# A change to a kernel

A Trainium2 kernel in raw Bass. Each change is traced through the code before it is run; then its result is given, and at the end why.

## The inputs

From the reference program:

~~~python
D_MODEL = 1024
BATCH = 1
SEQ = 512
DEPTH = 1
DEC_BATCH = 8
DEC_SEQ = 1
PAST_LEN = 1024
PAGE_SIZE = 128
LRU_WIDTH = D_MODEL // 2
LRU_BLOCKS = 8
LRU_BLOCK = LRU_WIDTH // LRU_BLOCKS
CONV_WIDTH = 4
LRU_C = 8.0
N_HEADS = 8
N_KV_HEADS = 2
HEAD_DIM = 64
Q_PER_KV = N_HEADS // N_KV_HEADS
ATTN_WIDTH = N_HEADS * HEAD_DIM
KV_WIDTH = N_KV_HEADS * HEAD_DIM
WINDOW = 128
BLOCK = 128
MIX_WIDTH = LRU_WIDTH + ATTN_WIDTH
IN_WIDTH = 2 * LRU_WIDTH + ATTN_WIDTH + 2 * KV_WIDTH
SPLITS = (LRU_WIDTH, 2 * LRU_WIDTH, 2 * LRU_WIDTH + ATTN_WIDTH, 2 * LRU_WIDTH + ATTN_WIDTH + KV_WIDTH)
N_GROUPS = 4
EXPERTS_PER_GROUP = 8
N_EXPERTS = N_GROUPS * EXPERTS_PER_GROUP
TOP_K = 2
D_EXPERT = D_MODEL // 4
DEEPNORM_ALPHA = (2.0 * DEPTH) ** 0.25
DEEPNORM_BETA = (8.0 * DEPTH) ** -0.25
LN_EPS = 1e-5
RMS_EPS = 1e-6
kernel_name = 'hymba_rglru_swa_sink_hier_moe_deepnorm_step'
~~~

The reference program's inputs, by name, type and shape:

~~~text
x_prompt: float32 [1, 512, 1024]
x_sample: float32 [8, 1, 1024]
c_prompt: float32 [1, 1024]
c_sample: float32 [8, 1024]
state_conv: float32 [1, 8, 3, 512]
state_h: float32 [1, 8, 512]
cache_k: float32 [1, 8, 128, 2, 64]
cache_v: float32 [1, 8, 128, 2, 64]
w_ada: float32 [1, 1024, 6144]
b_ada: float32 [1, 6144]
w_in: float32 [1, 1024, 1792]
conv_w: float32 [1, 4, 512]
conv_b: float32 [1, 512]
w_rg_a: float32 [1, 8, 64, 64]
b_rg_a: float32 [1, 8, 64]
w_rg_x: float32 [1, 8, 64, 64]
b_rg_x: float32 [1, 8, 64]
lru_lambda: float32 [1, 512]
sinks: float32 [1, 8]
g_lru: float32 [1, 512]
g_attn: float32 [1, 512]
w_out: float32 [1, 1024, 1024]
ln1_g: float32 [1, 1024]
ln1_b: float32 [1, 1024]
w_group: float32 [1, 1024, 4]
b_group: float32 [1, 4]
w_router: float32 [1, 4, 1024, 8]
b_router: float32 [1, 4, 8]
w_gate: float32 [1, 32, 1024, 256]
w_up: float32 [1, 32, 1024, 256]
w_down: float32 [1, 32, 256, 1024]
ln2_g: float32 [1, 1024]
ln2_b: float32 [1, 1024]
~~~

## The kernel

This version passes the check below. Parts that the changes do not touch are left out, as marked.

~~~python
import concourse.bass as bass
from concourse import mybir
from contextlib import ExitStack
F32 = mybir.dt.float32
BF16 = mybir.dt.bfloat16
I32 = mybir.dt.int32
U32 = mybir.dt.uint32
ALU = mybir.AluOpType
ACT = mybir.ActivationFunctionType
AX = mybir.AxisListType
P = 128
D = 1024
KD = D // P
T = 512
NS = 8
NT = T + NS
TT = T // P
HALF = 256
NC = NS + 1
W = 512
# ... lines 21 to 25 left out
G = NH // NKV
WIN = 128
NG, EPG, NE = 4, 8, 32
# ... lines 29 to 36 stand in the diff
SCALE = HD ** -0.5
NEG = -1e30
NOWHERE = 1 << 20
# ... lines 40 to 43 left out
def build(nc, A, O):
    ctx = ExitStack()
    with ctx:
        base = (nc.sbuf_base + 63) // 64 * 64
        size = {"x": 20480, "h": 16640, "y": 16640, "w": 32768, "m": 20480, "r": 98304}
        at, here = {}, base
# ... lines 50 to 53 left out
        def place(name, shape, off, dt=F32):
            return nc.alloc_sbuf_tensor_at(name, shape, dt, offset=off)
        def row(name, shape, region, off, dt=F32):
            return place(name, shape, at[region] + off, dt)
        def small(name, shape, dt=F32):
            n = 1
            for s in shape[1:]:
                n *= s
            n *= 2 if dt == BF16 else 4
            t = place(name, shape, small_at[0], dt)
            small_at[0] += (n + 31) // 32 * 32
            assert small_at[0] <= nc.sbuf_usable_end, small_at
            return t
# ... lines 67 to 80 left out
        X = row("X", [P, 2, D], "w", 0)
        XT = row("XT", [P, 2, KD, P], "w", 8192)
        silu_g = row("silu_g", [P, DE], "w", 16384)
        z = row("z", [P, DE], "w", 17408)
        zT = row("zT", [P, 2, P], "w", 18432)
        yo = row("yo", [P, 2, D], "w", 19456)
# ... lines 87 to 97 left out
        mod = row("mod", [P, 5, D], "m", 0)
        sq = row("sq", [P, 2 * FW, NT], "h", 0)
        smod = row("smod", [NS, 4, D], "h", 0)
        ada = row("ada", [P, 4, 2048], "r", 0)
# ... lines 102 to 110 stand in the diff
        qT = row("qT", [P, FW, NT], "r", 71744)
        kTz = row("kTz", [P, NKV, 2, T], "r", 57344)
        vtok = row("vtok", [P, TT, P], "r", 65536)
        kvT = row("kvT", [P, 2, NT], "r", 67584)
        PT = row("PT", [P, 2, NKV, G * P], "r", 80064)
        Pm = [row("P0", [P, NH, 2 * P], "r", 88256), row("P1", [P, NH, 2 * P], "h", 4 * NT * 4)]
        u = row("u", [P, 2, D], "r", 73728)
        h2 = row("h2", [P, 2, D], "r", 81920)
        h2T = row("h2T", [P, KD, P], "r", 90112)
        wr = row("wr", [P, KD, NG + NE], "r", 94208)
        LGT = row("LGT", [NG + NE, P], "r", 95360)
        lg = row("lg", [P, NG + NE], "r", 95872)
# ... lines 123 to 131 stand in the diff
        ident = small("ident", [P, P])
        mask = small("mask", [P, 2, P])
        tri = small("tri", [P, P], BF16)
        ones_bf = small("ones_bf", [P, P], BF16)
        ones = small("ones", [P, 32])
        iota_e = small("iota_e", [P, NE])
        iota_g = small("iota_g", [P, NE])
        iota_i = small("iota_i", [P, 2, NE], I32)
        pair_id = small("pair_id", [P, TT + 1, 2, 2], I32)
# ... lines 141 to 163 left out
        ei = small("ei", [P, 8], U32)
        rt = small("rt", [P, 16])
        gexp = small("gexp", [P, NG])
# ... lines 167 to 183 stand in the diff
        ada_in = [sem(f"ada_in{i}") for i in range(4)]
# ... lines 185 to 192 stand in the diff
        small_ps, small_ready = sem("small_ps"), sem("small_ready")
        ada_used, m_ready, m_stored = sem("ada_used"), sem("m_ready"), sem("m_stored")
        mT_ps, mT_ready = sem("mT_ps"), sem("mT_ready")
        h_v, h_a = sem("h_v"), sem("h_a")
        win_ps, zin_ready = sem("win_ps"), sem("zin_ready")
        xc_ready, gate_ps, gate_tanh, decay_ready = sem("xc_ready"), sem("gate_ps"), sem("gate_tanh"), sem("decay_ready")
        bnorm_ready, broot_ready, lru_done, gelu_ready = sem("bnorm_ready"), sem("broot_ready"), sem("lru_done"), sem("gelu_ready")
        sp_exp, sp_x, ylru = sem("sp_exp"), sem("sp_x"), sem("ylru")
        kv_ready, q_ready = sem("kv_ready"), sem("q_ready")
        vt_ps, vt_ready, tail_ps, tail_ready = sem("vt_ps"), sem("vt_ready"), sem("tail_ps"), sem("tail_ready")
        kcT_ps, kcT_ready, qz_ready, ss_ps = sem("kcT_ps"), sem("kcT_ready"), sem("qz_ready"), sem("ss_ps")
        snb_ready, sexp_done, sP_ready, sPT_ps, sPT_ready, sO_ps, sO_stored = (sem(n) for n in (
            "snb_ready", "sexp_done", "sP_ready", "sPT_ps", "sPT_ready", "sO_ps", "sO_stored"))
        S_ps, S_masked, nb_ready, exp_done, rden_ready, P_ready = (sem(n) for n in (
            "S_ps", "S_masked", "nb_ready", "exp_done", "rden_ready", "P_ready"))
        PT_ps, PT_ready, O_ps, O_stored = (sem(n) for n in ("PT_ps", "PT_ready", "O_ps", "O_stored"))
        sq_ready, ss_sum_ps, ms_ready, rs_ready, rsT_ps, rT_ready = (sem(n) for n in (
            "sq_ready", "ss_sum_ps", "ms_ready", "rs_ready", "rsT_ps", "rT_ready"))
        wout_scaled, L_ps, A_ps, L_ready, A_used = (sem(n) for n in (
            "wout_scaled", "L_ps", "A_ps", "L_ready", "A_used"))
        var_ready, std_ready, norm_ready, xhat_ready, x1_ready, h2_ready = (sem(n) for n in (
            "var_ready", "std_ready", "norm_ready", "xhat_ready", "x1_ready", "h2_ready"))
        h2_stored = [sem("h2_stored0"), sem("h2_stored1")]
        h2T_ps, h2T_v, h2T_a, lgT_ps, lgT_ready, lg_ps = (sem(n) for n in (
# ... lines 217 to 224 stand in the diff
        y_out = [sem("y_out0"), sem("y_out1")]
        experts_done, yy_in, out_ready, out_done = sem("experts_done"), [sem(f"yy_in{i}") for i in range(TT + 1)], sem("out_ready"), [sem("out_done0"), sem("out_done1")]
        f_used, xhat2_ready = sem("f_used"), sem("xhat2_ready")
        state_done, cache_done = sem("state_done"), sem("cache_done")
        dve_step, act_step, pool_step = sem("dve_step"), sem("act_step"), sem("pool_step")
        ORDER = [0, 1, 2, 3, 8, 9, 10, 11, 12, 13, 4, 5, 6, 7]
        WCH = [0, 1, 4, 5, 6, 2, 3]
# ... lines 232 to 239 stand in the diff
        wg_d = A["w_gate"][0].rearrange("e (p k) f -> e p k f", k=KD)
        wu_d = A["w_up"][0].rearrange("e (p k) f -> e p k f", k=KD)
        wd_d = A["w_down"][0].rearrange("e (p k) d -> e p k d", k=2)
        @block.sync
        def _(sp):
# ... lines 245 to 253 left out
            wi = pair_rows(A["w_in"][0])
            for n, c in enumerate(WCH):
                if n >= 3:
                    sp.wait_ge(win_ps, 4 * (n - 2))
                sp.dma_start(win[:, n % 3, :, :], wi[:, :, c * 256:(c + 1) * 256]).then_inc(win_in[n % 3], 16)
# ... lines 259 to 268 stand in the diff
                for g in range(4):
                    c0 = r * 2048 + g * 512
                    sp.dma_start(md[:, c0:c0 + 512], m_sb[32 * g:32 * g + NC, r, :]).then_inc(m_stored, 16)
            sp.wait_ge(ylru, FW)
            sp.wait_ge(m_stored, 16 * 8)
# ... lines 274 to 280 stand in the diff
            for n, i in enumerate((2, 4, 3)):
                sp.dma_start(mod[:, n, :], m_dram[NS:NC, i, :].broadcast_to((P, D))).then_inc(mod_in, 16)
            sp.dma_start(mod[:, 3, :], A["ln1_g"].broadcast_to((P, D))).then_inc(mod_in, 16)
            sp.dma_start(mod[:, 4, :], A["ln1_b"].broadcast_to((P, D))).then_inc(mod_in, 16)
# ... lines 285 to 287 left out
            sp.wait_ge(O_stored, 2 * TT)
            sp.dma_start(wr[:, :, 0:NG], pair_rows(A["w_group"][0])).then_inc(wr_in, 16)
# ... lines 290 to 322 stand in the diff
                    sp.dma_start(yy[0:n, t, c, :], y_dram[c * NT + t * P:c * NT + t * P + n, :]).then_inc(yy_in[t], 16)
            yp = O[0][0].rearrange("(t p) d -> t p d", p=P)
            for t, n in TILES:
# ... lines 326 to 331 left out
        def _(pool):
            steps = [0]
            def link(ins):
                steps[0] += 1
                ins.then_inc(pool_step, 1)
                pool.wait_ge(pool_step, steps[0])
            def step(ins):
                steps[0] += 1
                ins.then_inc(pool_step, 1)
            step(pool.memset(ident[:, :], 0.0))
            step(pool.memset(cT[:, :, :], 0.0))
            step(pool.memset(b_row[:, :, :], 0.0))
            step(pool.memset(mask[:, :, :], 0.0))
            step(pool.memset(ones[:, :], 1.0))
            step(pool.memset(ones_bf[:, :], 1.0))
# ... lines 347 to 359 stand in the diff
            pool.affine_select(out=ident[:, :], in_=ident[:, :], compare_op=ALU.not_equal, fill=1.0, base=0,
                               pattern=[[-1, P]], channel_multiplier=1).then_inc(consts, 1)
            step(pool.affine_select(out=mask[:, 0, :], in_=mask[:, 0, :], compare_op=ALU.is_ge, fill=NEG, base=0,
                                    pattern=[[1, P]], channel_multiplier=-1))
            step(pool.affine_select(out=mask[:, 1, :], in_=mask[:, 1, :], compare_op=ALU.is_ge, fill=NEG, base=0,
                                    pattern=[[-1, P]], channel_multiplier=1))
            step(pool.affine_select(out=tri[:, :], in_=tri[:, :], compare_op=ALU.is_gt, fill=0.0, base=0,
                                    pattern=[[1, P]], channel_multiplier=-1))
            link(pool.affine_select(out=bsel[:, :, :], in_=bsel[:, :, :], compare_op=ALU.is_ge, fill=0.0, base=0,
                                    pattern=[[P, 2], [-32, NS]], channel_multiplier=1))
# ... lines 370 to 375 stand in the diff
            for j in range(4):
                pool.dma_start(b_row[32 * j:32 * j + NC, :, :],
                               A["b_ada"].rearrange("a (r j n) -> a r j n", r=3, j=4)[:, :, j, :].broadcast_to((NC, 3, 512))).then_inc(brow_in, 16)
# ... lines 379 to 384 left out
            for j in range(KD, 3 * KD):
                pool.wait_ge(ada_used, j - 3)
                pool.dma_start(ada[:, j % 4, :], wa[:, j % KD, (j // KD) * 2048:(j // KD + 1) * 2048]).then_inc(ada2_in[j % 4], 16)
                if j == 2 * KD:
                    pool.wait_ge(tab_init, 16)
# ... lines 390 to 413 left out
            pool.wait_ge(tab_init, 16)
            def scatter(t, n):
# ... lines 416 to 422 stand in the diff
                link(pool.tensor_tensor(u[0:n, t % 2, :], u[0:n, t % 2, :], mod[0:n, 3, :], ALU.mult))
# ... lines 424 to 447 stand in the diff
            def scatter_y(par_, n):
                outputs = counted(n + 1)
                pool.wait_ge(y_v, outputs)
                pool.wait_ge(y_a, outputs)
# ... lines 452 to 491 stand in the diff
                if t >= 2:
                    pool.wait_ge(out_done[t % 2], 16 * (t // 2))
                pool.tensor_tensor(yout[0:n, t % 2, :], ff[0:n, t % 2, :], mod[0:n, 4, :], ALU.add).then_inc(out_ready, 1)
        @block.scalar
        def _(act):
            steps = [0]
            def link(ins):
                steps[0] += 1
                ins.then_inc(act_step, 1)
                act.wait_ge(act_step, steps[0])
            act.dma_start(prm[0:16, :], A["conv_w"][0].rearrange("k (f p) -> (k f) p", p=P)).then_inc(small_in, 16)
            for n, a in enumerate(("conv_b", "b_rg_a", "b_rg_x", "lru_lambda", "g_lru", "g_attn")):
                v = A[a][0]
                v = v.rearrange("(f n) e -> f (n e)", n=2) if a in ("b_rg_a", "b_rg_x") else v.rearrange("(f p) -> f p", p=P)
                act.dma_start(prm[16 + 4 * n:20 + 4 * n, :], v).then_inc(small_in, 16)
            act.dma_start(stt_in[0:24, :], A["state_conv"][0].rearrange("b k n -> (b k) n")).then_inc(small_in, 16)
            act.dma_start(stt_in[24:32, :], A["state_h"][0]).then_inc(small_in, 16)
            act.dma_start(sinks8[:, 0, :], A["sinks"].broadcast_to((P, NH))).then_inc(small_in, 16)
# ... lines 510 to 515 left out
            act.dma_start(brt[NG:NG + NE, :], A["b_router"][0].rearrange("g (e a) -> (g e) a", a=1)).then_inc(kv_in, 16)
# ... lines 517 to 545 left out
            for q, f in enumerate(ORDER):
                b0 = (q % 2) * 2
                if q < FW:
# ... lines 549 to 554 left out
                    act.activation(xb[:, q % 2, S0 + CW - 1:CONV:CW], B[b0 + 1][:, T - HALF:NT - HALF], ACT.Copy).then_inc(zin_ready, 1)
# ... lines 556 to 559 left out
                elif q < GELU_AT:
                    if q == K_AT:
                        act.wait_ge(kz_zero, 2)
                        act.wait_ge(tab_init, 16)
# ... lines 564 to 599 left out
            def evacuate_PT(b):
                first = pt_count(b)
                kbs = (0, 1) if b else (1,)
                for n, (kb, kv) in enumerate((kb, kv) for kb in kbs for kv in range(NKV)):
                    act.wait_ge(PT_ps, first + n + 1)
# ... lines 605 to 634 left out
            def after(t, n):
# ... lines 636 to 640 left out
                act.activation(gexp[0:n, :], lg8[0:n, 0:NG], ACT.Exp, bias=rt[0:n, 0:1], accum_out=rt[0:n, 2:3]).then_inc(top_exp, 1)
                act.activation(rt[0:n, 3:4], rt[0:n, 1:2], ACT.Exp).then_inc(top_exp, 1)
            act.wait_ge(rT_ready, 3)
            for i in range(TT + 2):
# ... lines 645 to 647 left out
                if i >= 1:
                    after(*TILES[i - 1])
            def pair(n, par_):
                act.wait_ge(XT_ps, 2 * n + 2)
                act.activation(XT[:, par_, 4:8, :], B[1][:, :].rearrange("p (k m) -> p k m", m=P), ACT.Copy).then_inc(XT_a, 1)
                act.wait_ge(gu_ps, n + 1)
                act.activation(silu_g[:, :], B[2 + par_][:, 0:DE], ACT.Silu).then_inc(silu_done, 1)
# ... lines 655 to 687 stand in the diff
            for t, n in TILES:
                act.wait_ge(yy_in[t], 32)
                act.activation(yy[0:n, t, 0, :], yy[0:n, t, 0, :], ACT.Copy, scale=wt[0:n, t, 0:1]).then_inc(f_used, 1)
                if t >= 1:
                    std2(*TILES[t - 1])
            std2(*TILES[TT])
        @block.vector
        def _(dve):
            steps = [0]
            def link(ins):
                steps[0] += 1
                ins.then_inc(dve_step, 1)
                dve.wait_ge(dve_step, steps[0])
            def step(ins):
                steps[0] += 1
                ins.then_inc(dve_step, 1)
            def settle():
                dve.wait_ge(dve_step, steps[0])
# ... lines 706 to 712 left out
            dve.tensor_copy(hT[:, :, T:NT], B[6][:, 0:KD * NS].rearrange("p (k b) -> p k b", b=NS)).then_inc(xT_v, 1)
# ... lines 714 to 739 left out
            def modulation(r):
# ... lines 741 to 745 left out
                for p0 in range(plus[0], plus[1], 64):
                    dve.tensor_scalar(m_sb[p0:p0 + 64, r, :], m_sb[p0:p0 + 64, r, :], 1.0, None, ALU.add).then_inc(m_ready, 1)
# ... lines 748 to 760 left out
            for k in range(0, KD, 2):
                dve.tensor_scalar(hT[:, k, 0:T], hT[:, k, 0:T], mT[:, 1, k, NS:NC], mT[:, 0, k, NS:NC], ALU.mult, ALU.add).then_inc(h_v, 1)
# ... lines 763 to 885 left out
            dve.tensor_scalar(rs[:, :], B[4][:, 0:264], 1.0 / W, RMS_EPS, ALU.mult, ALU.add).then_inc(ms_ready, 1)
# ... lines 887 to 895 left out
            def layer_norm_stats(src, n, i):
# ... lines 897 to 900 left out
                dve.tensor_scalar(st1[0:n, 0:1], mv[0:n, 1:2], LN_EPS, None, ALU.add).then_inc(var_ready, 1)
# ... lines 902 to 905 left out
            def residual(t, n):
# ... lines 907 to 909 left out
                for c in range(2):
                    src = B[2 + c][:, :] if t < TT else B[0][64 + 32 * c:64 + 32 * c + n, :]
                    dve.scalar_tensor_tensor(out=u[0:n, t % 2, c * 512:(c + 1) * 512], in0=src, scalar=rT[0:n, t, 1:2],
                                             in1=u[0:n, t % 2, c * 512:(c + 1) * 512], op0=ALU.mult, op1=ALU.add).then_inc(A_used, 1)
# ... lines 914 to 918 left out
            def modulate2(t, n):
# ... lines 920 to 926 left out
                dve.tensor_tensor(h2[0:n, t % 2, :], h2[0:n, t % 2, :], shift, ALU.add).then_inc(h2_ready, 1)
            def routing(t, n):
# ... lines 929 to 931 left out
                dve.tensor_scalar(LGT[:, 0:n], B[6][0:NG + NE, 0:n], brt[:, 0:1], None, ALU.add).then_inc(lgT_ready, 1)
# ... lines 933 to 943 left out
                dve.tensor_tensor(rt[0:n, 1:2], e8[0:n, 1:2], e8[0:n, 0:1], ALU.subtract).then_inc(top_ready, 1)
# ... lines 945 to 948 left out
                dve.tensor_tensor(hot[0:n, t, :], oh[0:n, 0, :], oh[0:n, 1, :], ALU.add).then_inc(hot_ready, 1)
                dve.wait_ge(top_exp, 2 * (t + 1))
                link(dve.tensor_scalar(rt[0:n, 8:9], rt[0:n, 3:4], 1.0, rt[0:n, 2:3], ALU.add, ALU.mult))
                link(dve.reciprocal(wt[0:n, t, 0:1], rt[0:n, 8:9]))
                step(dve.tensor_tensor(wt[0:n, t, 1:2], wt[0:n, t, 0:1], rt[0:n, 3:4], ALU.mult))
                dve.wait_ge(rank_ps, t + 1)
# ... lines 955 to 965 stand in the diff
                    dve.wait_ge(smod_in, 64)
                if i <= TT:
                    residual(*TILES[i])
                if i >= 1:
                    routing(*TILES[i - 1])
# ... lines 971 to 978 stand in the diff
                dve.wait_ge(silu_done, n + 1)
                if not peeled:
# ... lines 981 to 1008 stand in the diff
                dve.wait_ge(f_used, t + 1)
                f = yy[0:n, t, 0, :]
                link(dve.scalar_tensor_tensor(out=f, in0=yy[0:n, t, 1, :], scalar=wt[0:n, t, 1:2], in1=f, op0=ALU.mult, op1=ALU.add))
                link(dve.tensor_tensor(f, f, gate, ALU.mult))
                link(dve.scalar_tensor_tensor(out=f, in0=x_tok[0:n, t, :], scalar=ALPHA, in1=f, op0=ALU.mult, op1=ALU.add))
# ... lines 1014 to 1020 left out
        def _(pe):
# ... lines 1022 to 1073 left out
            def project_in(q):
# ... lines 1075 to 1078 left out
                col = (ORDER[q] % 2) * P
# ... lines 1080 to 1149 left out
            def weigh(b):
                first = pt_count(b)
# ... lines 1152 to 1224 left out
            def route(t, n):
# ... lines 1226 to 1246 left out
                pe.transpose(B[6][0:n, 256:256 + NG + NE], LGT[:, 0:n], ident[0:NG + NE, 0:NG + NE]).then_inc(lg_ps, 1)
# ... lines 1248 to 1254 left out
                pe.matmul(B[7][0:n, 0:NE], tri[0:n, 0:n], hot[0:n, t, :], start=(t == 0), stop=True).then_inc(rank_ps, 1)
            for i in range(TT + 2):
                if i <= TT:
                    project_out(*TILES[i])
                if i >= 1:
                    route(*TILES[i - 1])
# ... lines 1261 to 1268 stand in the diff
                for k in range(KD):
# ... lines 1270 to 1310 stand in the diff
        "ln2_g", "ln2_b"]
_OUTS = [(1, T, D), (NS, 1, D), (1, 1, CW - 1, W), (1, 1, W), (1, 1, WIN, NKV, HD), (1, 1, WIN, NKV, HD),
         (1, NS, CW - 1, W), (1, NS, W), (1, NS, WIN, NKV, HD), (1, NS, WIN, NKV, HD)]
def kernel(**inputs):
# ... lines 1315 to 1319 left out
    for name in _INS:
        a = np.ascontiguousarray(inputs[name])
        arrays[f"in_{name}"] = a
        A[name] = nc.dram_tensor(f"in_{name}", a.shape, mybir.dt.from_np(a.dtype), kind="ExternalInput").ap()
# ... lines 1324 to 1328 left out
~~~

## The check

Each version is built for the chip and then run in the instruction-level simulator with its race detector on. The run must end, and the outputs must be finite and agree with the reference within bounds. A version can fail by a data race, a semaphore race, a deadlock, NaN or inf, wrong values, a read of memory that it has not written, or a refusal by the build. The simulator fills memory that was never written with NaN and refuses most reads of bytes that still belong to an earlier tile.

## Change 1, to the kernel above

~~~diff
--- before.py
+++ after.py
@@ -29,8 +29,12 @@
 DE = 256
 CAP = 64
 NPAIR = NE // 2
-ROUNDS = (NT + CAP - 1) // CAP
-SLOTS = NE * CAP
+ROWS = (NT + CAP - 1) // CAP * CAP
+MAXSTEP = (2 * NT + (CAP - 1) * NPAIR) // CAP
+TURNS = (MAXSTEP + 1) // 2
+MINTURNS = NPAIR // 2
+NSTEP = 2 * TURNS + 2
+TABROWS = (NE + 2) * ROWS
 ALPHA = 2.0 ** 0.25
 LN_EPS = 1e-5
 RMS_EPS = 1e-6
@@ -102,9 +106,9 @@
         win = row("win", [P, 3, KD, 256], "r", 32768)
         crow = row("crow", [NC, D], "r", 57344)
         csil = row("csil", [NC, D], "r", 61440)
-        fill = row("fill", [P, ROUNDS * SLOTS // P * 2], "r", 65536, I32)
-        prm = row("prm", [40, P], "r", 66688)
-        stt_in = row("stt_in", [32, W], "r", 67200)
+        fill = row("fill", [P, TABROWS * 2 // P], "r", 65536, I32)
+        prm = row("prm", [40, P], "r", 66784)
+        stt_in = row("stt_in", [32, W], "r", 67296)
         b_row = row("b_row", [P, 3, 512], "y", 4 * NT * 4)
         cT = row("cT", [P, KD, 32], "r", 96448)
         mT = row("mT", [P, 2, KD, NC], "r", 97472)
@@ -123,9 +127,9 @@
         le = row("le", [P, NE], "r", 96032)
         oh = row("oh", [P, 2, NE], "r", 96160)
         rs = row("rs", [P, 264], "r", 96448)
-        EXB = 24576
-        wgu = [row(f"wgu{s}", [P, 2, KD, DE], "r", s * EXB) for s in range(4)]
-        wdn = [row(f"wdn{s}", [P, 2, D], "r", s * EXB + 16384) for s in range(4)]
+        EXW = 2 * KD * DE + 2 * D
+        GU = 2 * KD * DE
+        wex = row("wex", [P, 4, EXW], "r", 0)
         yy = row("yy", [P, TT + 1, 2, D], "r", 0)
         ff = row("ff", [P, 2, D], "r", 81920)
         yout = row("yout", [P, 2, D], "w", 0)
@@ -167,17 +171,32 @@
         hot = small("hot", [P, TT + 1, NE], BF16)
         junk = small("junk", [P, NE])
         wt = small("wt", [P, TT + 1, 2])
-        rki = small("rki", [P, 2, 2], I32)
         slot = small("slot", [P, TT + 1, 2], U32)
-        over = small("over", [P, 1], I32)
-        idx_all = small("idx_all", [P, NPAIR + 1, 2], I32)
+        pmax = small("pmax", [P, NPAIR])
+        pnum_i = small("pnum_i", [P, 2, NPAIR], I32)
+        pnum = small("pnum", [P, NPAIR])
+        pend = small("pend", [P, NPAIR])
+        pend_i = small("pend_i", [P, NPAIR], I32)
+        sgrid_i = row("sgrid_i", [P, NSTEP, NPAIR], "y", 0, I32)
+        sgrid = row("sgrid", [P, NSTEP, NPAIR], "y", 4096)
+        past = row("past", [P, NSTEP, NPAIR], "y", 8192)
+        spair = small("spair", [P, 2, NSTEP])
+        srow = small("srow", [P, NSTEP])
+        row_i = small("row_i", [P, NSTEP], I32)
+        row0 = small("row0", [P, NSTEP])
+        tabrow = small("tabrow", [P, NSTEP], I32)
+        place_i = small("place_i", [P, NSTEP], I32)
+        spair_i = small("spair_i", [P, NSTEP], I32)
+        wneed = small("wneed", [P, NSTEP], I32)
+        turns = small("turns", [P, 2], I32)
+        cur = small("cur", [P, 2], I32)
         idx = small("idx", [P, 2, 2], I32)
         mark = small("mark", [P, 1])
         B = [ctx.enter_context(nc.psum_tensor(f"B{i}", [P, 512], F32)) for i in range(8)]
         m_dram = nc.dram_tensor("m_dram", (NC, 6, D), F32).ap()
         h_dram = nc.dram_tensor("h_dram", (NT, D), F32).ap()
         y_dram = nc.dram_tensor("y_dram", (2 * NT, D), F32).ap()
-        table = nc.dram_tensor("table", (ROUNDS * SLOTS, 2), I32).ap()
+        table = nc.dram_tensor("table", (TABROWS, 2), I32).ap()
         def sem(name):
             return ctx.enter_context(nc.semaphore(name))
         c_in, x_in, small_in, kv_in, brow_in, wrg_in = (sem(n) for n in ("c_in", "x_in", "small_in", "kv_in", "brow_in", "wrg_in"))
@@ -185,8 +204,7 @@
         ada2_in = [sem(f"ada2_in{i}") for i in range(4)]
         win_in = [sem(f"win_in{i}") for i in range(3)]
         wout_in, mod_in, smod_in, lnp_in, wr_in = (sem(n) for n in ("wout_in", "mod_in", "smod_in", "lnp_in", "wr_in"))
-        gu_in = [sem(f"gu_in{i}") for i in range(2)]
-        dn_in = [sem(f"dn_in{i}") for i in range(2)]
+        w_in, w_ready = [sem(f"w_in{i}") for i in range(2)], sem("w_ready")
         consts, sink_zero, wrg_zero, kz_zero, X_zero = (sem(n) for n in ("consts", "sink_zero", "wrg_zero", "kz_zero", "X_zero"))
         csil_ready, cT_ps, cT_ready = sem("csil_ready"), sem("cT_ps"), sem("cT_ready")
         xT_ps, xT_v, xT_a, xs_ps = sem("xT_ps"), sem("xT_v"), sem("xT_a"), sem("xs_ps")
@@ -217,8 +235,9 @@
             "h2T_ps", "h2T_v", "h2T_a", "lgT_ps", "lgT_ready", "lg_ps"))
         top_ready, top_exp, hot_ready, rank_ps, slot_ready = (sem(n) for n in (
             "top_ready", "top_exp", "hot_ready", "rank_ps", "slot_ready"))
-        tab_init, tab_done, count_ps, over_ready = (sem(n) for n in ("tab_init", "tab_done", "count_ps", "over_ready"))
-        idx_in, idx_cur = sem("idx_in"), sem("idx_cur")
+        tab_init, tab_done, count_ps, steps_ready, grid_ready = (sem(n) for n in (
+            "tab_init", "tab_done", "count_ps", "steps_ready", "grid_ready"))
+        idx_in, idx_cur = [sem("idx_in0"), sem("idx_in1")], sem("idx_cur")
         X_in = [sem("X_in0"), sem("X_in1")]
         XT_ps, XT_v, XT_a, gu_ps, silu_done, z_ready, zT_ps, zT_ready, y_ps, y_v, y_a = (sem(n) for n in (
             "XT_ps", "XT_v", "XT_a", "gu_ps", "silu_done", "z_ready", "zT_ps", "zT_ready", "y_ps", "y_v", "y_a"))
@@ -232,8 +251,8 @@
         GELU_AT, Q_AT, K_AT = 10, 4, 8
         HALVES = [(0, HALF), (HALF, NT - HALF)]
         TILES = [(t, P) for t in range(TT)] + [(TT, NS)]
-        def tok(t, n):
-            return slice(t * P, t * P + n)
+        def over_steps(v):
+            return v[:, :].rearrange("p (a n) -> p a n", a=1).broadcast_to((P, NSTEP, NPAIR))
         block = ctx.enter_context(nc.Block())
         def pair_rows(ap):
             return ap.rearrange("(p k) n -> p k n", k=KD)
@@ -259,10 +278,9 @@
             sp.wait_ge(ada_used, 24)
             sp.wait_ge(win_ps, 2 * len(ORDER))
             def load_expert(e, s, par_):
-                sp.dma_start(wgu[s][:, 0, :, :], wg_d[e]).then_inc(gu_in[par_], 16)
-                sp.dma_start(wgu[s][:, 1, :, :], wu_d[e]).then_inc(gu_in[par_], 16)
-            def load_down(e, s, par_):
-                sp.dma_start(wdn[s][:, :, :], wd_d[e]).then_inc(dn_in[par_], 16)
+                sp.dma_start(wex[:, s, 0:KD * DE], wg_d[e].rearrange("p k f -> p (k f)")).then_inc(w_in[par_], 16)
+                sp.dma_start(wex[:, s, KD * DE:GU], wu_d[e].rearrange("p k f -> p (k f)")).then_inc(w_in[par_], 16)
+                sp.dma_start(wex[:, s, GU:EXW], wd_d[e].rearrange("p k d -> p (k d)")).then_inc(w_in[par_], 16)
             md = m_dram.rearrange("i a n -> i (a n)")
             for r in (1, 2):
                 sp.wait_ge(m_ready, 2 * r)
@@ -274,7 +292,6 @@
             sp.dma_start(wout[:, :, :], A["w_out"][0].rearrange("(f p) n -> p f n", p=P)).then_inc(wout_in, 16)
             for s in range(2):
                 load_expert(s, s, 0)
-                load_down(s, s, 0)
             sp.wait_ge(sO_stored, 2)
             sp.wait_ge(state_done, 16 * 8)
             sp.wait_ge(cache_done, 16 * 3)
@@ -290,33 +307,32 @@
             for g in range(NG):
                 sp.dma_start(wr[:, :, NG + g * EPG:NG + (g + 1) * EPG], pair_rows(A["w_router"][0, g])).then_inc(wr_in, 16)
             load_expert(2, 2, 1)
-            load_down(2, 2, 1)
             sp.wait_ge(slot_ready, TT + 1)
             sp.wait_ge(h2_stored[0], 16 * (TT // 2 + 1))
             sp.wait_ge(h2_stored[1], 16 * (TT // 2))
             load_expert(3, 3, 1)
-            load_down(3, 3, 1)
             for n, a in ((3, "ln2_g"), (4, "ln2_b")):
                 sp.dma_start(mod[:, n, :], A[a].broadcast_to((P, D))).then_inc(lnp_in, 16)
             sp.dma_start(mod[:, 0, :], m_dram[NS:NC, 5, :].broadcast_to((P, D))).then_inc(lnp_in, 16)
-            def load_pair(i, n, par_):
-                sp.wait_ge(y_ps, n - 1)
+            sp.wait_ge(w_in[0], 96)
+            sp.sem_inc(w_ready, 1)
+            sp.wait_ge(steps_ready, 1)
+            def load_pair(i, par_):
+                last_step = sp.value_load(pend_i[0:1, bass.ds(2 * i + (par_ - 2), 1)], min_val=1, max_val=MAXSTEP)
+                sp.wait_ge(y_ps, last_step)
                 for q in range(2):
                     e = 4 * i + (2 * par_ + q)
                     s = 2 * par_ + q
-                    sp.dma_start(wgu[s][:, 0, :, :], wg_d[bass.ds(e, 1)].rearrange("a p k f -> p (a k) f")).then_inc(gu_in[par_], 16)
-                    sp.dma_start(wgu[s][:, 1, :, :], wu_d[bass.ds(e, 1)].rearrange("a p k f -> p (a k) f")).then_inc(gu_in[par_], 16)
-                    sp.dma_start(wdn[s][:, :, :], wd_d[bass.ds(e, 1)].rearrange("a p k d -> p (a k) d")).then_inc(dn_in[par_], 16)
+                    sp.dma_start(wex[:, s, 0:KD * DE], wg_d[bass.ds(e, 1)].rearrange("a p k f -> p (a k f)")).then_inc(w_in[par_], 16)
+                    sp.dma_start(wex[:, s, KD * DE:GU], wu_d[bass.ds(e, 1)].rearrange("a p k f -> p (a k f)")).then_inc(w_in[par_], 16)
+                    sp.dma_start(wex[:, s, GU:EXW], wd_d[bass.ds(e, 1)].rearrange("a p k d -> p (a k d)")).then_inc(w_in[par_], 16)
+                sp.wait_ge(w_in[1 - par_], 96 * i + 96 * par_)
+                sp.sem_inc(w_ready, 1)
             with sp.Fori(1, NPAIR // 2) as i:
-                load_pair(i, 2 * i, 0)
-                load_pair(i, 2 * i + 1, 1)
-            sp.wait_ge(over_ready, 1)
-            some_over = sp.value_load(over[0:1, 0:1], min_val=0, max_val=1)
-            with sp.If(some_over > 0):
-                with sp.Fori(1, ROUNDS) as r:
-                    with sp.Fori(0, NPAIR // 2) as i:
-                        load_pair(i, r * NPAIR + 2 * i, 0)
-                        load_pair(i, r * NPAIR + 2 * i + 1, 1)
+                load_pair(i, 0)
+                load_pair(i, 1)
+            sp.wait_ge(w_in[1], 96 * (NPAIR // 2))
+            sp.sem_inc(w_ready, 1)
             sp.wait_ge(experts_done, 1)
             for t, n in TILES:
                 for c in range(2):
@@ -347,13 +363,15 @@
             step(pool.memset(tri[:, :], 1.0))
             step(pool.memset(bsel[:, :, :], 1.0))
             step(pool.memset(fill[:, :], NOWHERE))
-            step(pool.memset(idx_all[:, :, :], NOWHERE))
             step(pool.memset(lg8[:, :], NEG))
             pool.memset(sink_s[:, :], 0.0).then_inc(sink_zero, 1)
             pool.memset(wrg[:, :, :, :], 0.0).then_inc(wrg_zero, 1)
             step(pool.iota(iota_i[:, 0, :], pattern=[[1, NE]], base=0, channel_multiplier=0))
             step(pool.iota(iota_i[:, 1, :].rearrange("p (g e) -> p g e", e=EPG), pattern=[[1, NG], [0, EPG]],
                            base=0, channel_multiplier=0))
+            pool.wait_ge(pool_step, steps[0])
+            for q in range(2):
+                link(pool.iota(row_i[64 * q:64 * q + 64, :], pattern=[[CAP, NSTEP]], base=q * ROWS, channel_multiplier=1))
             for c in range(2):
                 step(pool.iota(pair_id[:, :, c, 0], pattern=[[P, TT + 1]], base=0, channel_multiplier=1))
                 link(pool.iota(pair_id[:, :, c, 1], pattern=[[P, TT + 1]], base=c * NT, channel_multiplier=1))
@@ -370,6 +388,7 @@
             step(pool.affine_select(out=bsel[:, :, :], in_=bsel[:, :, :], compare_op=ALU.is_ge, fill=0.0, base=31,
                                     pattern=[[-P, 2], [32, NS]], channel_multiplier=-1))
             step(pool.tensor_copy(iota_e[:, :], iota_i[:, 0, :]))
+            step(pool.tensor_copy(row0[:, :], row_i[:, :]))
             pool.wait_ge(pool_step, steps[0])
             pool.tensor_copy(iota_g[:, :], iota_i[:, 1, :]).then_inc(consts, 1)
             pool.dma_start(table.rearrange("(p n) w -> p (n w)", p=P), fill[:, :]).then_inc(tab_init, 16)
@@ -416,7 +435,7 @@
                 pool.wait_ge(slot_ready, t + 1)
                 for c in range(2):
                     pool.indirect_dma_start(table[:, :], bass.IndirectOffsetOnAxis(ap=slot[0:n, t, c:c + 1], axis=0),
-                                            pair_id[0:n, t, c, :], None, bounds_check=ROUNDS * SLOTS - 1,
+                                            pair_id[0:n, t, c, :], None, bounds_check=TABROWS - 1,
                                             oob_is_err=False).then_inc(tab_done, 16)
             for t, n in TILES:
                 pool.wait_ge(xhat_ready, t + 1)
@@ -424,24 +443,33 @@
                 pool.tensor_tensor(x_tok[0:n, t, :], u[0:n, t % 2, :], mod[0:n, 4, :], ALU.add).then_inc(x1_ready, 1)
                 if t >= 1:
                     scatter(*TILES[t - 1])
-            scatter(*TILES[TT])
             pool.wait_ge(L_ps, TT + 1)
             pool.wait_ge(A_ps, TT)
             pool.memset(X[:, :, :], 0.0).then_inc(X_zero, 1)
+            link(pool.iota(sgrid_i[:, :, :], pattern=[[1, NSTEP], [0, NPAIR]], base=0, channel_multiplier=0))
+            pool.tensor_copy(sgrid[:, :, :], sgrid_i[:, :, :]).then_inc(grid_ready, 1)
+            scatter(*TILES[TT])
             pool.wait_ge(X_zero, 1)
             pool.wait_ge(tab_done, 16 * 2 * (TT + 1))
             pool.wait_ge(h2_stored[0], 16 * (TT // 2 + 1))
             pool.wait_ge(h2_stored[1], 16 * (TT // 2))
-            slots = table.rearrange("(r j s) w -> r s j w", r=ROUNDS, s=P)
-            pool.dma_start(idx_all[:, 0:NPAIR, :], slots[0]).then_inc(idx_in, 16)
-            pool.wait_ge(idx_in, 16)
-            def counted(value):
-                value = value if isinstance(value, int) else pool.to_reg(value)
+            pool.wait_ge(steps_ready, 1)
+            def counted(*values):
+                values = [v if isinstance(v, int) else pool.to_reg(v) for v in values]
                 pool.wait_ge(tab_init, 16)
-                return value
-            def start_gather(par_, col, g):
-                pool.tensor_copy(idx[:, par_, :], idx_all[:, bass.ds(col, 1), :].rearrange("p a w -> p (a w)")).then_inc(idx_cur, 1)
-                pool.wait_ge(idx_cur, counted(g + 1))
+                return values if len(values) > 1 else values[0]
+            def start_gather(par_, i, s, x_free):
+                pool.tensor_copy(cur[:, par_:par_ + 1], tabrow[:, bass.ds(s, 1)]).then_inc(idx_cur, 1)
+                pool.wait_ge(idx_cur, counted(s + 1))
+                pool.indirect_dma_start(idx[:, par_, :], None, table[:, :],
+                                        bass.IndirectOffsetOnAxis(ap=cur[:, par_:par_ + 1], axis=0),
+                                        bounds_check=TABROWS - 1, oob_is_err=False).then_inc(idx_in[par_], 16)
+                if x_free is None:
+                    pool.wait_ge(idx_in[par_], 16 * i + 16)
+                else:
+                    entries, transposed = counted(16 * i + 16, x_free)
+                    pool.wait_ge(idx_in[par_], entries)
+                    pool.wait_ge(XT_ps, transposed)
                 pool.indirect_dma_start(X[:, par_, :], None, h_dram[:, :],
                                         bass.IndirectOffsetOnAxis(ap=idx[:, par_, 0:1], axis=0),
                                         bounds_check=NT - 1, oob_is_err=False).then_inc(X_in[par_], 16)
@@ -452,40 +480,26 @@
                 pool.indirect_dma_start(y_dram[:, :], bass.IndirectOffsetOnAxis(ap=idx[:, par_, 1:2], axis=0),
                                         yo[:, par_, :], None, bounds_check=2 * NT - 1,
                                         oob_is_err=False).then_inc(y_out[par_], 16)
-            def pairs(r, first_loop):
-                n0 = r * NPAIR
-                g0 = r * (NPAIR + 1)
-                start_gather(0, 0, g0)
-                def turn(i, peeled):
-                    n = n0 + 2 * i
-                    g = g0 + 2 * i
-                    if not peeled:
-                        pool.wait_ge(XT_ps, 2 * n)
-                        pool.wait_ge(y_out[1], 8 * n)
-                    start_gather(1, 2 * i + 1, g + 1)
-                    scatter_y(0, n)
-                    pool.wait_ge(XT_ps, 2 * (n + 1))
-                    pool.wait_ge(y_out[0], 8 * n + 16)
-                    start_gather(0, 2 * i + 2, g + 2)
-                    scatter_y(1, n + 1)
-                if first_loop:
-                    turn(0, True)
-                    with pool.Fori(1, NPAIR // 2) as i:
-                        turn(i, False)
-                else:
-                    with pool.Fori(0, NPAIR // 2) as i:
-                        turn(i, False)
-                pool.wait_ge(y_out[0], 8 * n0 + 8 * NPAIR)
-                pool.wait_ge(y_out[1], 8 * n0 + 8 * NPAIR)
-                pool.wait_ge(X_in[0], 16 * (NPAIR // 2 + 1) * (r + 1))
-            pairs(0, True)
-            pool.wait_ge(over_ready, 1)
-            some_over = pool.value_load(over[0:1, 0:1], min_val=0, max_val=1)
-            with pool.If(some_over > 0):
-                with pool.Fori(1, ROUNDS) as r:
-                    pool.dma_start(idx_all[:, 0:NPAIR, :], slots[bass.ds(r, 1)].rearrange("a s j w -> s (a j) w")).then_inc(idx_in, 16)
-                    pool.wait_ge(idx_in, counted(16 * r + 16))
-                    pairs(r, False)
+            def turn(i, peeled):
+                if not peeled:
+                    pool.wait_ge(y_out[1], 16 * i)
+                start_gather(1, i, 2 * i + 1, None if peeled else 4 * i)
+                scatter_y(0, 2 * i)
+                pool.wait_ge(y_out[0], 16 * i + 16)
+                start_gather(0, i + 1, 2 * i + 2, 4 * i + 2)
+                scatter_y(1, 2 * i + 1)
+            start_gather(0, 0, 0, None)
+            turn(0, True)
+            with pool.Fori(1, MINTURNS) as i:
+                turn(i, False)
+            nturns = pool.value_load(turns[0:1, 0:1], min_val=MINTURNS, max_val=TURNS)
+            with pool.Fori(MINTURNS, TURNS) as i:
+                with pool.If(nturns > i):
+                    turn(i, False)
+            scattered, gathered = counted(16 * nturns, 16 * nturns + 16)
+            pool.wait_ge(y_out[0], scattered)
+            pool.wait_ge(y_out[1], scattered)
+            pool.wait_ge(X_in[0], gathered)
             pool.memset(mark[:, :], 0.0).then_inc(experts_done, 1)
             for t, n in TILES:
                 pool.wait_ge(xhat2_ready, t + 1)
@@ -655,33 +669,21 @@
                 act.wait_ge(zT_ps, n + 1)
                 act.activation(zT[:, :, :], B[4][:, 0:2 * P].rearrange("p (k m) -> p k m", m=P), ACT.Copy).then_inc(zT_ready, 1)
                 act.wait_ge(y_ps, n + 1)
-            def pair_tail(n, par_):
+            def pair_tail(par_):
                 act.activation(yo[:, par_, 512:D], B[6][:, :], ACT.Copy).then_inc(y_a, 1)
-            def round_(r, first):
-                n0 = r * NPAIR
-                def turn(i, peeled):
-                    n = n0 + 2 * i
-                    pair(n, 0)
+            def turn(i, peeled):
+                for par_ in range(2):
+                    pair(2 * i + par_, par_)
                     if not peeled:
-                        act.wait_ge(y_out[0], 8 * n)
-                    pair_tail(n, 0)
-                    pair(n + 1, 1)
-                    if not peeled:
-                        act.wait_ge(y_out[1], 8 * n)
-                    pair_tail(n + 1, 1)
-                if first:
-                    turn(0, True)
-                    with act.Fori(1, NPAIR // 2) as i:
-                        turn(i, False)
-                else:
-                    with act.Fori(0, NPAIR // 2) as i:
-                        turn(i, False)
-            round_(0, True)
-            act.wait_ge(over_ready, 1)
-            some_over = act.value_load(over[0:1, 0:1], min_val=0, max_val=1)
-            with act.If(some_over > 0):
-                with act.Fori(1, ROUNDS) as r:
-                    round_(r, False)
+                        act.wait_ge(y_out[par_], 16 * i)
+                    pair_tail(par_)
+            turn(0, True)
+            with act.Fori(1, MINTURNS) as i:
+                turn(i, False)
+            nturns = act.value_load(turns[0:1, 0:1], min_val=MINTURNS, max_val=TURNS)
+            with act.Fori(MINTURNS, TURNS) as i:
+                with act.If(nturns > i):
+                    turn(i, False)
             def std2(t, n):
                 act.wait_ge(var_ready, TT + 2 + t)
                 act.activation(st1[0:n, 1:2], st1[0:n, 0:1], ACT.Sqrt).then_inc(std_ready, 1)
@@ -955,11 +957,7 @@
                 for c in range(2):
                     link(dve.tensor_tensor_reduce(out=junk[0:n, :], in0=B[7][0:n, 0:NE], in1=oh[0:n, c, :], scale=1.0, scalar=0.0,
                                                   op0=ALU.mult, op1=ALU.add, accum_out=rt[0:n, 10 + c:11 + c]))
-                link(dve.tensor_copy(rki[0:n, 0, :], rt[0:n, 10:12]))
-                step(dve.tensor_scalar(rki[0:n, 1, :], rki[0:n, 0, :], 6, None, ALU.arith_shift_right))
-                link(dve.scalar_tensor_tensor(out=rt[0:n, 12:14], in0=rt[0:n, 6:8], scalar=float(CAP), in1=rt[0:n, 10:12],
-                                              op0=ALU.mult, op1=ALU.add))
-                dve.scalar_tensor_tensor(out=slot[0:n, t, :], in0=rki[0:n, 1, :], scalar=float(SLOTS - CAP), in1=rt[0:n, 12:14],
+                dve.scalar_tensor_tensor(out=slot[0:n, t, :], in0=rt[0:n, 6:8], scalar=float(ROWS), in1=rt[0:n, 10:12],
                                          op0=ALU.mult, op1=ALU.add).then_inc(slot_ready, 1)
             for i in range(TT + 2):
                 if i == TT:
@@ -971,8 +969,27 @@
                 if i <= TT:
                     modulate2(*TILES[i])
             dve.wait_ge(count_ps, 1)
-            link(dve.tensor_reduce(rt[:, 14:15], B[5][:, 0:NE], AX.X, ALU.max))
-            dve.tensor_scalar(over[:, :], rt[:, 14:15], float(CAP), None, ALU.is_gt).then_inc(over_ready, 1)
+            dve.wait_ge(grid_ready, 1)
+            link(dve.tensor_reduce(pmax[:, :], B[5][:, 0:NE].rearrange("p (a b) -> p a b", b=2), AX.X, ALU.max))
+            link(dve.tensor_scalar(pnum_i[:, 0, :], pmax[:, :], 1.0, float(CAP - 1), ALU.max, ALU.add))
+            link(dve.tensor_scalar(pnum_i[:, 1, :], pnum_i[:, 0, :], 6, None, ALU.arith_shift_right))
+            link(dve.tensor_copy(pnum[:, :], pnum_i[:, 1, :]))
+            link(dve.tensor_tensor_scan(pend[:, :], ones[:, 0:NPAIR], pnum[:, :], 0.0, ALU.mult, ALU.add))
+            step(dve.tensor_copy(pend_i[:, :], pend[:, :]))
+            link(dve.tensor_tensor(past[:, :, :], sgrid[:, :, :], over_steps(pend), ALU.is_ge))
+            link(dve.tensor_reduce(spair[:, 0, :], past[:, :, :], AX.X, ALU.add))
+            link(dve.tensor_tensor(past[:, :, :], past[:, :, :], over_steps(pnum), ALU.mult))
+            link(dve.tensor_reduce(spair[:, 1, :], past[:, :, :], AX.X, ALU.add))
+            link(dve.scalar_tensor_tensor(out=srow[:, :], in0=spair[:, 0, :], scalar=float(2 * ROWS), in1=row0[:, :],
+                                          op0=ALU.mult, op1=ALU.add))
+            step(dve.scalar_tensor_tensor(out=tabrow[:, :], in0=spair[:, 1, :], scalar=float(-CAP), in1=srow[:, :],
+                                          op0=ALU.mult, op1=ALU.add))
+            link(dve.tensor_copy(spair_i[:, :], spair[:, 0, :]))
+            step(dve.tensor_scalar(place_i[:, :], spair_i[:, :], 1, None, ALU.bitwise_and))
+            step(dve.tensor_scalar(wneed[:, :], spair[:, 0, :], float(NPAIR - 1), 1.0, ALU.min, ALU.add))
+            link(dve.tensor_scalar(turns[:, 1:2], pend[:, NPAIR - 1:NPAIR], 1.0, None, ALU.add))
+            dve.tensor_scalar(turns[:, 0:1], turns[:, 1:2], 1, None, ALU.arith_shift_right).then_inc(steps_ready, 1)
+            dve.wait_ge(steps_ready, 1)
             def pair(n, par_, peeled):
                 dve.wait_ge(XT_ps, 2 * n + 1)
                 dve.tensor_copy(XT[:, par_, 0:4, :], B[0][:, :].rearrange("p (k m) -> p k m", m=P)).then_inc(XT_v, 1)
@@ -981,28 +998,19 @@
                     dve.wait_ge(zT_ps, n)
                 dve.tensor_tensor(z[:, :], silu_g[:, :], B[2 + par_][:, DE:2 * DE], ALU.mult).then_inc(z_ready, 1)
                 dve.wait_ge(y_ps, n + 1)
-            def round_(r, first):
-                n0 = r * NPAIR
-                def turn(i, peeled):
-                    n = n0 + 2 * i
-                    for par_ in range(2):
-                        pair(n + par_, par_, peeled and par_ == 0)
-                        if not peeled:
-                            dve.wait_ge(y_out[par_], 8 * n)
-                        dve.tensor_copy(yo[:, par_, 0:512], B[5][:, :]).then_inc(y_v, 1)
-                if first:
-                    turn(0, True)
-                    with dve.Fori(1, NPAIR // 2) as i:
-                        turn(i, False)
-                else:
-                    with dve.Fori(0, NPAIR // 2) as i:
-                        turn(i, False)
-            round_(0, True)
-            dve.wait_ge(over_ready, 1)
-            some_over = dve.value_load(over[0:1, 0:1], min_val=0, max_val=1)
-            with dve.If(some_over > 0):
-                with dve.Fori(1, ROUNDS) as r:
-                    round_(r, False)
+            def turn(i, peeled):
+                for par_ in range(2):
+                    pair(2 * i + par_, par_, peeled and par_ == 0)
+                    if not peeled:
+                        dve.wait_ge(y_out[par_], 16 * i)
+                    dve.tensor_copy(yo[:, par_, 0:512], B[5][:, :]).then_inc(y_v, 1)
+            turn(0, True)
+            with dve.Fori(1, MINTURNS) as i:
+                turn(i, False)
+            nturns = dve.value_load(turns[0:1, 0:1], min_val=MINTURNS, max_val=TURNS)
+            with dve.Fori(MINTURNS, TURNS) as i:
+                with dve.If(nturns > i):
+                    turn(i, False)
             dve.wait_ge(lnp_in, 48)
             for t, n in TILES:
                 gate = mod[:, 0, :] if t < TT else smod[0:NS, 3, :]
@@ -1261,8 +1269,11 @@
             for t, n in TILES:
                 last = pe.matmul(B[5][:, 0:NE], ones_bf[0:n, :], hot[0:n, t, :], start=(t == 0), stop=(t == TT))
             last.then_inc(count_ps, 1)
-            def pair(n, turn, r, par_, peeled):
-                pe.wait_ge(X_in[par_], 16 * turn + 16 + (16 * r if par_ == 0 else 0))
+            def pair(i, par_, peeled):
+                n = 2 * i + par_
+                place = pe.value_load(place_i[0:1, bass.ds(n, 1)], min_val=0, max_val=1)
+                need = pe.value_load(wneed[0:1, bass.ds(n, 1)], min_val=1, max_val=NPAIR)
+                pe.wait_ge(X_in[par_], 16 * i + 16)
                 if not (peeled and par_ == 0):
                     pe.wait_ge(XT_v, n)
                     pe.wait_ge(XT_a, n)
@@ -1270,41 +1281,45 @@
                     last = pe.transpose(B[k // 4][:, (k % 4) * P:(k % 4 + 1) * P], X[:, par_, k::KD], ident[:, :])
                     if k % 4 == 3:
                         last.then_inc(XT_ps, 1)
-                pe.wait_ge(gu_in[par_], 64 * turn + 64)
+                pe.wait_ge(w_ready, need)
                 pe.wait_ge(XT_v, n + 1)
                 pe.wait_ge(XT_a, n + 1)
-                for k in range(KD):
-                    for q in range(2):
-                        last = pe.matmul(B[2 + par_][64 * q:64 * q + 64, :], XT[:, par_, k, 64 * q:64 * q + 64],
-                                         wgu[2 * par_ + q][:, :, k, :], start=(k == 0), stop=(k == KD - 1))
-                last.then_inc(gu_ps, 1)
+                for pl in range(2):
+                    with pe.If(place > 0 if pl else place < 1):
+                        for k in range(KD):
+                            for q in range(2):
+                                gu = wex[:, 2 * pl + q, 0:GU].rearrange("p (c k f) -> p c k f", c=2, k=KD)
+                                last = pe.matmul(B[2 + par_][64 * q:64 * q + 64, :], XT[:, par_, k, 64 * q:64 * q + 64],
+                                                 gu[:, :, k, :], start=(k == 0), stop=(k == KD - 1))
+                        last.then_inc(gu_ps, 1)
                 pe.wait_ge(z_ready, n + 1)
                 for k in range(2):
                     last = pe.transpose(B[4][:, k * P:(k + 1) * P], z[:, k::2], ident[:, :])
                 last.then_inc(zT_ps, 1)
-                pe.wait_ge(dn_in[par_], 32 * turn + 32)
                 pe.wait_ge(zT_ready, n + 1)
                 if not (peeled and par_ == 0):
                     pe.wait_ge(y_v, n)
                     pe.wait_ge(y_a, n)
-                for k in range(2):
-                    for c in range(2):
-                        for q in range(2):
-                            last = pe.matmul(B[5 + c][64 * q:64 * q + 64, :], zT[:, k, 64 * q:64 * q + 64],
-                                             wdn[2 * par_ + q][:, k, c * 512:(c + 1) * 512], start=(k == 0), stop=(k == 1))
-                last.then_inc(y_ps, 1)
-            def turn(i, r, peeled):
-                for par_ in range(2):
-                    pair(r * NPAIR + 2 * i + par_, r * (NPAIR // 2) + i, r, par_, peeled)
-            pe.wait_ge(over_ready, 1)
-            turn(0, 0, True)
-            with pe.Fori(1, NPAIR // 2) as i:
-                turn(i, 0, False)
-            some_over = pe.value_load(over[0:1, 0:1], min_val=0, max_val=1)
-            with pe.If(some_over > 0):
-                with pe.Fori(1, ROUNDS) as r:
-                    with pe.Fori(0, NPAIR // 2) as i:
-                        turn(i, r, False)
+                for pl in range(2):
+                    with pe.If(place > 0 if pl else place < 1):
+                        for k in range(2):
+                            for c in range(2):
+                                for q in range(2):
+                                    dn = GU + k * D + c * 512
+                                    last = pe.matmul(B[5 + c][64 * q:64 * q + 64, :], zT[:, k, 64 * q:64 * q + 64],
+                                                     wex[:, 2 * pl + q, dn:dn + 512], start=(k == 0), stop=(k == 1))
+                        last.then_inc(y_ps, 1)
+            def turn(i, peeled):
+                pair(i, 0, peeled)
+                pair(i, 1, peeled)
+            pe.wait_ge(steps_ready, 1)
+            turn(0, True)
+            with pe.Fori(1, MINTURNS) as i:
+                turn(i, False)
+            nturns = pe.value_load(turns[0:1, 0:1], min_val=MINTURNS, max_val=TURNS)
+            with pe.Fori(MINTURNS, TURNS) as i:
+                with pe.If(nturns > i):
+                    turn(i, False)
 _INS = ["x_prompt", "x_sample", "c_prompt", "c_sample", "state_conv", "state_h", "cache_k", "cache_v", "w_ada", "b_ada",
         "w_in", "conv_w", "conv_b", "w_rg_a", "b_rg_a", "w_rg_x", "b_rg_x", "lru_lambda", "sinks", "g_lru", "g_attn",
         "w_out", "ln1_g", "ln1_b", "w_group", "b_group", "w_router", "b_router", "w_gate", "w_up", "w_down",
~~~

### Trace

1. Hunks in order.
   - Constants: ROWS = 576, MAXSTEP = 2048 // 64 = 32, TURNS = 16, MINTURNS = 8, NSTEP = 34, TABROWS = 34·576 = 19584.
   - `fill` is resized, `prm` and `stt_in` move in "r"; `wgu`/`wdn` become `wex`.
   - New small tiles; `sgrid_i`, `sgrid` and `past` go into "y"; `table` is resized.
   - Semaphores: `w_in`, `w_ready`, `steps_ready`, `grid_ready` and an `idx_in` pair replace `gu_in`, `dn_in`, `over_ready` and the single `idx_in`.
   - SP: whole-expert loads; the reload waits on `y_ps` through a loaded register.
   - Pool: `row_i`, `row0`, the grid, the last scatter moved, table entries gathered per step.
   - ACT, DVE, PE: one loop of steps replaces rounds; DVE computes the schedule; PE picks a weight place with `If`.

2. Layout. `fill` is 306 int32, 1224 bytes, 65536 to 66760, below `prm` at 66784. `prm` takes 512 and ends at 67296, where `stt_in` starts; that ends at 69344, inside the span of `kvT` (67584 to 71744), as its old end 69248 was. Whether each later overwrite waits for the last read is in lines left out, but the tiles sharing the bytes are unchanged: `prm` under `vtok`, `stt_in` under `vtok` and `kvT`. `wex` is 4·6144·4 = 98304 bytes, exactly region "r", and place s starts at 24576·s. The small tiles grow by roughly 1.6 KiB net; the total needs lines left out and cannot be formed.

3. Can steps exceed 32? For pair maximum m, the count is (max(m,1)+63)>>6. With z empty pairs the sum is at most (1040 + 1008 + z)/64, and z ≤ 15 leaves 32 after flooring. Every pair has at least one step, so there are at least 16 steps and `turns` = (total+1)>>1 lies in 8 to 16. The `value_load` bounds hold.

4. Table rows. `slot` = expert·576 + rank, with rank at most 519, so experts do not overlap. `spair[:, 0]` counts pairs with pend ≤ s, and `spair[:, 1]` sums their step counts, the start of the current pair. `tabrow` = pair·1152 + q·576 + 64·(s − start) + (p mod 64), provided `iota` counts channels from its first partition. Does it do so for `row_i[64 * q:64 * q + 64, :]`? The Trainium skill does not say. Counting from the instruction's own start makes q = 1 begin at 576, which fits the formula; a residual risk stays.

5. Steps past the end. Steps gathered run to 2·turns, at most total + 1. There `spair` is 16, giving rows from 32·576 to at most 18432 + 576 + 64 + 63 = 19135, below 19584. Those rows hold NOWHERE, so the X gather and y scatter are dropped by the bounds checks. X keeps finite data from the memset or an earlier gather. `place_i` is 0 and `wneed` is min(16,15)+1 = 16: pair 14's weights are read and the result discarded.

6. DVE schedule. `pmax` reads B[5] after `count_ps`; PE cannot overwrite B[5] before `pe.wait_ge(steps_ready, 1)`. The scan with `ones` gives inclusive ends. Are `pend_i`, `tabrow`, `place_i`, `wneed`, issued with `step`, complete when `steps_ready` rises? The `link` on `turns[:, 1:2]` waits for the whole `dve_step` count, and the final shift follows it. The shift and mask read int32 tiles with integer immediates. Each dependent read has a `link` before it; the Trainium skill's VectorE page says that DRAIN does not protect a read after write. `row0` and `ones` come from Pool instructions completed before `grid_ready`.

7. Does the grid trample "y"? Pool writes `sgrid_i` only after `L_ps` reaches 5 and `A_ps` reaches 4, the waits that also free `wout` for X. The A_ps line for the sample tile is left out, but `residual` reads its A part from B[0], and nothing printed reads "y" later. `past` ends at 10368 of 16640. Moving `scatter(*TILES[TT])` below these waits makes no cycle: PE finishes project_out(4) before route(4), without that scatter; `grid_ready` likewise precedes it.

8. Weights. SP: w_in[0] ≥ 96 is pair 0 (two experts, three DMAs of 16), w_ready = 1. load_pair(1,0) waits y_ps ≥ pend[0], reloads place 0 with pair 2, waits w_in[1] ≥ 96, w_ready = 2. load_pair(1,1) waits pend[1], loads pair 3, waits w_in[0] ≥ 192, w_ready = 3. At i = 7, par 1: w_in[0] ≥ 768, w_ready = 15; then w_in[1] ≥ 768 gives 16. Can two batches fill one wait? Pair 3 goes out after w_in[1] ≥ 96, and pair 4 after w_in[0] ≥ 192, so only full counts of earlier batches are met. Can SP block PE? The wait for pend[0] comes before w_ready = 2, but pair 0's steps need only 1; likewise at pend[1] pair 1 needs only 2. The last loads precede pairs 14 and 15. No cycle.

9. Reload against PE reads. `y_ps` rises on the last down-projection matmul of a step; the skill's TensorE page has matmuls finish in program order, so reaching pend[n] means pair n's weights are no longer read. Exactly one of `place > 0`, `place < 1` holds, so `gu_ps` and `y_ps` rise once a step.

10. Pool's turn. Step 0: idx_cur 1, idx_in[0] 16. Turn 0: step 1 with idx_cur 2 and idx_in[1] 16; scatter 0; y_out[0] ≥ 16; step 2 with idx_cur 3, idx_in[0] 32, XT_ps ≥ 2. Middle turn i = 5: y_out[1] ≥ 80, step 11, idx_in[1] ≥ 96, XT_ps ≥ 20 (steps 0 to 9 transposed); then y_out[0] ≥ 96, step 12, idx_in[0] ≥ 112, XT_ps ≥ 22. Is `idx` overwritten while a DMA uses it? The scatter that read it is closed by y_out, and the X gather by the chain X_in, PE, y_v, Pool. `cur` is free once the previous entry of its parity arrived. The last turn leaves X_in[0] at 16·nturns + 16 and y_out at 16·nturns, as waited.

11. PE, ACT, DVE. PE's X_in ≥ 16i + 16 matches one gather per parity per turn. yo is rewritten after y_out[par_] ≥ 16i, all i earlier scatters. ACT reads `turns` without waiting on `steps_ready`, yet its first turn waits XT_ps, raised by PE after its `steps_ready` wait. B[4] reuse is closed by `zT_ready` of the previous step, B[5] and B[6] by y_v and y_a.

12. Tail and removed names. yy overlays `wex` only after `experts_done`, which follows every scatter, and all w_in counts are waited on SP. Printed uses of `over`, `idx_all`, `rki` and `tok` are gone; left-out lines cannot be checked. The DRAM rearranges merge k with a contiguous f.

13. No fault followed to the end. The riskiest access is the weight reload into a place that PE may still read, closed by `sp.wait_ge(y_ps, last_step)` with `w_ready` behind each completed load. Remaining risks are small-tile space and the `iota` channel base. The forecast is a pass.

Verdict before the run: it passes the check (chance of passing: 77 in 100).

### Result

The version passed the check.

## Why change 1 passed

A near version failed with a data race:

~~~text
RaceCondition: Serialization hazard (Pool instruction with Q7 core 4 writing SBUF partitions 64-79 then Pool instruction with Q7 core 0 writing SBUF partitions 64-79): the earlier instruction is Pool instruction #19 and engine Pool is only synchronized with Pool instructions through #4 when the current instruction issues; two Q7 cores both reading, or both writing, the same 16 SBUF partitions at the same time can corrupt data and hang the Pool engine (seen on trn2 hardware). Make the Pool engine wait for the earlier instruction's completion before it issues the current one.
Earlier instruction:
[cut]
~~~

From that version to this one (the hunks that bear on the fault; 3 others are left out):

~~~diff
--- before.py
+++ after.py
@@ -370,6 +370,7 @@
             step(pool.iota(iota_i[:, 1, :].rearrange("p (g e) -> p g e", e=EPG), pattern=[[1, NG], [0, EPG]],
                            base=0, channel_multiplier=0))
+            pool.wait_ge(pool_step, steps[0])
             for q in range(2):
-                step(pool.iota(row_i[64 * q:64 * q + 64, :], pattern=[[CAP, NSTEP]], base=q * ROWS, channel_multiplier=1))
+                link(pool.iota(row_i[64 * q:64 * q + 64, :], pattern=[[CAP, NSTEP]], base=q * ROWS, channel_multiplier=1))
             for c in range(2):
                 step(pool.iota(pair_id[:, :, c, 0], pattern=[[P, TT + 1]], base=0, channel_multiplier=1))
~~~

The place closest to failure is the new pair of Pool `iota` instructions on `row_i[64 * q:64 * q + 64, :]`. In a Pool compute instruction the Q7 cores are counted from the operand's start partition, so for q = 1 core 0 writes partitions 64-79, the same partitions that core 4 writes in an instruction starting at partition 0. Program order on Pool does not order the cores against each other; the GPSIMD page says consecutive Pool instructions are no barrier.

The near version issued both with `step`, which increments `pool_step` without waiting. Its message names exactly that pair of cores on partitions 64-79, with Pool synchronized only through #4 when the later instruction issued, so that nothing had waited for #19. Instruction #19 is likely one of the full-height instructions shortly before, such as the `iota_i` iota; the message as shown is cut before it names the instruction.

In the passing version `pool.wait_ge(pool_step, steps[0])` drains every counted Pool instruction before q = 0, and `link` makes the engine wait after each half. The second `link` also keeps the following `pair_id` iota, which starts at partition 0, off partitions 64-79 until core 0 is done. The rule that two cores must not write the same 16 partitions together comes from the message.

On a chip. No chip run of this version is shown, and a pass in the simulator leaves that open.

The trace in hindsight. The forecast was right, but the deciding place was missed: step 4 looked at `row_i` only for its values and never asked which Q7 core writes partitions 64-79, and step 13 named the weight reload as the riskiest access. Steps 8 and 9 on that reload recount correctly: 96 per pair, 768 after eight, `w_ready` 16. Step 3's 32 and step 5's 19135 also hold.

The pass settles the doubt in step 4 about the channel base in the simulator, and the small-tile space left open in steps 2 and 13, since the build accepted it. Steps 2, 7 and 12 leaned on left-out lines.

To carry over. When a change adds a Pool compute instruction whose operand starts at a partition other than 0, work out which Q7 core serves each 16 partitions, counted from that start, and check for a completion wait both before and after it against neighbours with another start.
